# A change to a kernel

A Trainium2 kernel in raw Bass. Each change is traced through the code before it is run; then its result is given, and at the end why.

## The inputs

From the reference program:

~~~python
D_MODEL = 1024
BATCH = 1
SEQ = 1024
DEPTH = 1
DEC_BATCH = 8
DEC_SEQ = 4
PAST_LEN = 256
PAGE_SIZE = 128
HEAD_DIM = 64
N_HEADS = D_MODEL // HEAD_DIM
H_A = N_HEADS // 2
H_B = N_HEADS - H_A
KVH_B = 2
GROUP_B = H_B // KVH_B
IDX_HEADS = 8
IDX_DIM = 64
PATTERNS = ((128, 1), (512, 4), (2048, 16))
MAX_WINDOW = 2048
BAND = 128
TOPK_MAX = 256
QBLOCK = 128
ROPE_THETA = 500000.0
ROPE_DIM = HEAD_DIM // 4
D_FF = -(-8 * D_MODEL // (3 * 256)) * 256
EPS = 1e-6
PROJ_SIZES = (H_A * HEAD_DIM, H_A * HEAD_DIM, H_A * HEAD_DIM,
              H_B * HEAD_DIM, KVH_B * HEAD_DIM, KVH_B * HEAD_DIM,
              IDX_HEADS * IDX_DIM, IDX_DIM, IDX_HEADS)
PROJ_WIDTH = sum(PROJ_SIZES)
kernel_name = "hybrid_dilated_dsa_decoder_step"
_drawn_inputs = setup_inputs
def setup_inputs(seed: int = 0) -> dict:
    key = jax.random.key(seed)
    ks = jax.random.split(key, 24)
    f32 = jnp.float32
    n_pages = PAST_LEN // PAGE_SIZE
    n_pool = (5 * DEC_BATCH * n_pages + 3) // 4
    win_buf = min(MAX_WINDOW, PAST_LEN)
    nrm = lambda k, shape, scale=1.0: jax.random.normal(k, shape, f32) * scale
    gain = lambda k, shape: 1.0 + 0.02 * jax.random.normal(k, shape, f32)
    perm = jax.random.permutation(ks[8], n_pool)
    page_table = perm[:DEC_BATCH * n_pages].reshape(DEC_BATCH, n_pages).astype(jnp.int32)
    return {
        "x_prompt": nrm(ks[0], (BATCH, SEQ, D_MODEL)),
        "x_sample": nrm(ks[1], (DEC_BATCH, DEC_SEQ, D_MODEL)),
        "state_win_k": nrm(ks[2], (DEPTH, DEC_BATCH, win_buf, H_A, HEAD_DIM)),
        "state_win_v": nrm(ks[3], (DEPTH, DEC_BATCH, win_buf, H_A, HEAD_DIM)),
        "cache_k": nrm(ks[4], (DEPTH, n_pool, PAGE_SIZE, KVH_B, HEAD_DIM)),
        "cache_v": nrm(ks[5], (DEPTH, n_pool, PAGE_SIZE, KVH_B, HEAD_DIM)),
        "cache_idx_k": nrm(ks[6], (DEPTH, n_pool, PAGE_SIZE, IDX_DIM)),
        "page_table": page_table,
        "c_prompt": nrm(ks[7], (BATCH, D_MODEL)),
        "c_sample": nrm(ks[9], (DEC_BATCH, D_MODEL)),
        "w_ada": nrm(ks[10], (DEPTH, D_MODEL, 6 * D_MODEL), 0.5 * D_MODEL ** -0.5),
        "b_ada": nrm(ks[11], (DEPTH, 6 * D_MODEL), 0.02),
        "norm1_g": gain(ks[12], (DEPTH, D_MODEL)),
        "w_in": nrm(ks[13], (DEPTH, D_MODEL, PROJ_WIDTH), D_MODEL ** -0.5),
        "q_norm_a": gain(ks[14], (DEPTH, HEAD_DIM)),
        "k_norm_a": gain(ks[15], (DEPTH, HEAD_DIM)),
        "q_norm_b": gain(ks[16], (DEPTH, HEAD_DIM)),
        "k_norm_b": gain(ks[17], (DEPTH, HEAD_DIM)),
        "w_out": nrm(ks[18], (DEPTH, D_MODEL, D_MODEL), D_MODEL ** -0.5),
        "norm2_g": gain(ks[19], (DEPTH, D_MODEL)),
        "w_gate_up": nrm(ks[20], (DEPTH, D_MODEL, 2 * D_FF), D_MODEL ** -0.5),
        "w_down": nrm(ks[21], (DEPTH, D_FF, D_MODEL), D_FF ** -0.5),
    }
def setup_inputs(seed=0):
    import zlib
    import numpy as np
    out = dict(_drawn_inputs(seed))
    spreads = {}
    factors = {'norm1_g': 2.882,
     'q_norm_a': 8.0,
     'k_norm_a': 3.037,
     'q_norm_b': 8.0,
     'k_norm_b': 2.856,
     'norm2_g': 8.0}
    for name, (base, spread) in spreads.items():
        noise = np.random.default_rng([zlib.crc32(name.encode()), seed]).standard_normal(out[name].shape)
        drawn = base * np.exp(spread * noise) if base else spread * noise
        out[name] = __import__('jax').numpy.asarray(drawn.astype(out[name].dtype))
    for name, factor in factors.items():
        out[name] = (out[name] * factor).astype(out[name].dtype)
    return out
~~~

## The kernel

This version passes the check below. Parts that the changes do not touch are left out, as marked.

~~~python
from contextlib import ExitStack
import numpy as np
import concourse.bass as bass
from concourse import mybir
F32 = mybir.dt.float32
F32R = mybir.dt.float32r
BF16 = mybir.dt.bfloat16
U32 = mybir.dt.uint32
U8 = mybir.dt.uint8
I32 = mybir.dt.int32
ALU = mybir.AluOpType
ACT = mybir.ActivationFunctionType
AX = mybir.AxisListType
P = 128
D = 1024
KD = D // P
SEQ = 1024
NSEQ = 8
TSEQ = 4
NSAMP = NSEQ * TSEQ
TOK = SEQ + NSAMP
THIRD = TOK // 3
NTILE = SEQ // P
HD = 64
PAST = 256
NEWW = PAST + NSAMP
DFF = 2816
NF = DFF // P
EPS = 1e-6
NEG = -1e30
TOPK = 256
TOPK_S = (PAST + TSEQ) // 4
WCH = 256
IDXT = list(range(2, NTILE))
ROPE_H = 8
QA, KA, VA, QB, KB, VB, IQ, IK, IW, PROJ = 0, 512, 1024, 1536, 2048, 2176, 2304, 2816, 2880, 2888
PERS_END = 20480
# ... lines 38 to 103 left out
def build(nc, A):
    T = Tensors(nc)
    ctx = ExitStack()
    with ctx:
        def sem(name):
            return ctx.enter_context(nc.semaphore(name))
        bank = [ctx.enter_context(nc.psum_tensor(f"bank{b}", [P, 512], F32)) for b in range(4)]
        wide = [ctx.enter_context(nc.psum_tensor(f"wide{b}", [P, 1024], F32)) for b in range(2)]
        ident = T.at("ident", [P, P], F32, 0)
# ... lines 113 to 117 left out
        mask_b = T.at("mask_b", [P, 36 * P], BF16, T.end)
        pers = T.end
        assert pers <= PERS_END, pers
        moff = [P * (i * (i + 1) // 2) for i in range(NTILE)]
        S = dict(T=T, sem=sem, bank=bank, wide=wide, ident=ident, causal=causal, ones=ones, modT=modT,
                 vecT=vecT, mask_sb=mask_sb, mask_b=mask_b, moff=moff, pers=pers)
# ... lines 124 to 129 left out
    sem = S["sem"]
# ... lines 131 to 142 left out
    S.update(qn=qn, kn=kn, qst=qst, kst=kst, lst=lst, mask_a=mask_a, qS=qS, kH=kH, kL=kL)
    S.update(mask_in=sem("mask_in"), q_in=[sem(f"q_in{r}") for r in range(2)],
             kv_in=[sem(f"kv_in{r}") for r in range(2)], q_hi=sem("q_hi"), q_lo=sem("q_lo"), k_hi=sem("k_hi"),
             k_lo=sem("k_lo"), filled=sem("filled"), act_out=sem("act_out"), dve_out=sem("dve_out"))
def front(nc, A, S):
    T, sem, bank, wide = S["T"], S["sem"], S["bank"], S["wide"]
    ident, causal, ones, modT, vecT = S["ident"], S["causal"], S["ones"], S["modT"], S["vecT"]
    mask_sb, mask_b, moff = S["mask_sb"], S["mask_b"], S["moff"]
    ROWS = 6
# ... lines 152 to 167 left out
    rs = T.at("rs", [P, ROWS, 4], F32, T.end)
# ... lines 169 to 191 left out
    UB = T.end
    ubuf = T.at("ubuf", [P, ROWS, WCH], F32, UB)
# ... lines 194 to 196 left out
    LB = T.end
# ... lines 198 to 211 left out
    width = [(i + 1) * P for i in IDXT] + [NEWW]
    ioff = [sum(width[:a]) for a in range(7)]
    sco = T.at("sco", [P, sum(width)], F32, T.end)
# ... lines 215 to 232 left out
    sig = T.at("sig", [P, sum(width)], F32, LB)
# ... lines 234 to 240 left out
    BITS = 31
# ... lines 242 to 268 left out
    units = [(c, t) for c in range(len(proj)) for t in range(NTILE + 1)]
    NIDX = 3 * (NTILE + 1)
# ... lines 271 to 273 left out
    def unit_bank(u):
        return bank[u % 2] if u < NIDX else late_bank[(u - NIDX) % 4]
    START = ["x0", "x1", "x2", "small", "x3", "x4", "ada0", "x5", "x6", "ada1", "x7", "x8", "ada2", "rs", "ada3",
# ... lines 277 to 281 left out
    FIRST_TURN_AT = 6
    EARLY_SPLIT = 2
# ... lines 284 to 289 stand in the diff
        return kind(u) in ("qa", "ka", "qb", "kv")
    def roped(u):
        return normed(u) or kind(u) in ("iq", "ik")
    def heads(u):
        return {"kv": 2, "ik": 1}.get(kind(u), 4)
    norm_before = [sum(normed(v) for v in range(u)) for u in range(len(units) + 1)]
    rope_before = [sum(roped(v) for v in range(u)) for u in range(len(units) + 1)]
    GAIN = {"qa": 0, "ka": 1, "qb": 2, "kv": 3}
    def stores(u):
        c, t = units[u]
        kd, col, _ = proj[c]
        rows = NSAMP if t == NTILE else P
        tok = slice(t * P, t * P + rows)
        r = []
        if kd in ("qa", "qb"):
            base = col - QA if kd == "qa" else 512 + col - QB
# ... lines 306 to 324 left out
    nst = [0] * len(units)
# ... lines 326 to 328 left out
        nst[u] = tot[u % ROWS]
# ... lines 330 to 354 left out
    pads = sem("pads_then_rows_then_selections")
# ... lines 356 to 362 left out
    unit_norm = sem("unit_norm")
    cand_ready = sem("cand_ready")
    wide_tally = sem("wide_tally")
    unit_rope = sem("unit_rope")
    unit_st = [sem(f"unit_st{r}") for r in range(ROWS)]
# ... lines 368 to 404 left out
    with nc.Block() as block:
# ... lines 406 to 469 left out
        def _(pe):
# ... lines 471 to 523 left out
            def sample_rows(n):
                c = proj_no[n]
                pe.wait_ge(raw_in[n % 3], 16 * (n // 3 + 1))
                pe.wait_ge(pads, 2)
# ... lines 528 to 532 left out
            def project(n, turns=()):
# ... lines 534 to 550 left out
                                               start=(p == 0 and k == 0), stop=(p == 2 and k == KD - 1))
                        mm.then_inc(ikf_mm, 1)
                for t in range(NTILE + 1):
# ... lines 554 to 559 stand in the diff
                        pe.wait_ge(unit_read, u - 1)
                    if order[n][0] == "ik":
                        rows = P if t < NTILE else NSAMP
                        pe.wait_ge(ikf_out, min(2, (t * P + rows - 1) // THIRD) + 1)
                        pe.transpose(bank[u % 2][0:rows, 0:P], ikF[:, t * P:t * P + rows], ident[:]).then_inc(unit_mm, 1)
                        continue
                    dst = unit_bank(u)[:, 0:w]
# ... lines 567 to 593 left out
            def turn_first_head(y):
                src = (S["qst"], S["kst"], S["lst"])[y]
                pe.wait_ge(S["q_lo"] if y == 0 else S["k_lo"], 1)
                for half in range(2):
                    if y:
                        pe.wait_ge(S["dve_out"] if half else S["act_out"], y)
# ... lines 600 to 722 left out
        def _(act):
            def turned(t):
                rows = P if t < NTILE else NSAMP
                act.wait_ge(x_tr, 2 * t + 1)
                act.activation(xT[:, 0:4, t * P:t * P + rows],
                               x_bank[t % 2][0][:, 0:512].rearrange("p (k n) -> p k n", k=4)[:, :, 0:rows],
                               ACT.Copy).then_inc(x_lowT, 1)
# ... lines 730 to 733 left out
            def ada_evac(a):
# ... lines 735 to 737 left out
                act.activation(modn[:, a % 2, :], ada_bank[a][0][:, 0:WCH], ACT.Copy).then_inc(ada_nat, 1)
            def ada_bias(a):
                act.wait_ge(ada_tr, a + 1)
                for j in range(2):
                    m = 2 * PART[a] + j
                    last = act.activation(modT[:, m, :], ada_bank[a][1][:, 9 * j:9 * j + 9], ACT.Identity,
                                          bias=vecT[:, m:m + 1])
                last.then_inc(ada_done, 1)
            def split_w(n):
# ... lines 747 to 755 left out
                act.activation(whi[:, c % 2, :, 0:w], raw[:, n % 3, :, 0:w], ACT.Copy).then_inc(whi_done, 1)
            def root(u):
                if u >= 0 and normed(u):
                    act.wait_ge(unit_read, u + 1)
                    act.activation(sd[:, u % ROWS, 0:heads(u)], ss[:, u % ROWS, 0:heads(u)], ACT.Sqrt,
                                   scale=1.0 / HD, bias=EPS).then_inc(sd_ready, 1)
            def unit(u):
                c, t = units[u]
                kd, col, w = proj[c]
                src = unit_bank(u)
                act.wait_ge(unit_mm, u + 1)
                if kd == "iq":
                    act.activation(iqn[:, t, col - IQ:col - IQ + 256], src[:, 0:256], ACT.Copy).then_inc(unit_read, 1)
                elif kd == "ik":
                    rows = P if t < NTILE else NSAMP
                    c0 = P - 8 - HD
                    act.activation(ikn[0:rows, t, :], src[0:rows, c0:c0 + HD], ACT.Copy)
# ... lines 773 to 781 stand in the diff
                            last = act.activation(usq[:, u % 4, cols], src[:, cols], ACT.Square,
                                                  accum_out=ss[:, u % ROWS, h:h + 1])
                    last.then_inc(unit_read, 1)
            for step in START:
                if step[0] == "x":
                    turned(int(step[1:]))
# ... lines 788 to 790 left out
                elif step == "rs":
                    act.wait_ge(x_ss, NTILE + 1)
                    for rows, c0, c1 in ((P, 0, NTILE), (NSAMP, NTILE, NTILE + 1)):
                        act.activation(xss[0:rows, 1, c0:c1], xss[0:rows, 0, c0:c1], ACT.Sqrt, scale=1.0 / D,
                                       bias=EPS).then_inc(x_ss, 1)
# ... lines 796 to 804 left out
            for th in range(3):
                cols = slice(th * THIRD, min((th + 1) * THIRD, SEQ))
                if th == 2:
                    act.wait_ge(scaled_x, 4)
                    act.activation(xhi[:, :, SEQ:TOK], xnorm[:, :, SEQ:TOK], ACT.Copy).then_inc(xhi_done, 1)
                for k in range(KD):
                    act.wait_ge(xn_ready, th * KD + k + 1)
                    act.activation(xhi[:, k, cols], xnorm[:, k, cols], ACT.Identity,
                                   bias=modT[:, k, 0:1]).then_inc(xhi_done, 1)
            split_w(base + 1)
            def iq_high(h):
                if h >= 2:
                    act.wait_ge(tr_fill, 4 + 2 * (h - 1))
                act.activation((qst[:, h % 2] if h else q0st)[:, :, 0, :], iqn[:, 2:NTILE, h * HD:(h + 1) * HD],
                               ACT.Copy).then_inc(iq_hi, 1)
            def copy_out(x):
                act.wait_ge(tr_fill, x + 1)
                if x < 4:
                    dst = (ikH, ikL)[x // 2][:, (x % 2) * 512:(x % 2) * 512 + 512]
                    act.activation(dst, bank[2 + x % 2][:], ACT.Copy).then_inc(tr_out, 1)
# ... lines 825 to 881 left out
            def load_first_head():
                for r in range(ROWS):
                    act.wait_ge(unit_st[r], 16 * max(nst[u] for u in range(NIDX, NIDX + 3 * (NTILE + 1)) if u % ROWS == r))
# ... lines 885 to 893 left out
            def tally_wide(q):
                act.wait_ge(cand_ready, q + 1)
                for a in (4, 5):
                    last = act.activation(tally[:, ioff[a] - ioff[4]:ioff[a] - ioff[4] + width[a]], sig[:, ioff[a]:ioff[a] + width[a]], ACT.Sign,
                                          bias=cand[:, a:a + 1].bitcast(F32), accum_out=cnt[:, a:a + 1])
                last.then_inc(wide_tally, 1)
            def sample_relu():
# ... lines 901 to 909 stand in the diff
            ns = [n for n in range(ada_at + 3, len(order))]
            turns = []
            for n in ns:
                if n in ada_no:
# ... lines 914 to 916 left out
                    turns.append(ada_no[n])
                else:
# ... lines 919 to 921 left out
                    for t in range(NTILE + 1):
# ... lines 923 to 925 left out
                        if u == NIDX:
# ... lines 927 to 931 left out
                        if u >= len(units) - (NTILE + 1) + FIRST_TURN_AT:
                            y = t - FIRST_TURN_AT
                            for half, out in enumerate((S["act_out"], S["dve_out"])):
                                act.wait_ge(S["filled"], 2 * y + half + 1)
                                act.activation((S["qS"], S["kH"], S["kL"])[y][0][:, 512 * half:512 * half + 512],
                                               bank[2 + half][:], ACT.Copy).then_inc(out, 1)
                        if u == len(units) - (NTILE + 1) + FIRST_SPLIT_AT:
                            act.wait_ge(S["q_in"][0], 16)
                            act.activation(S["qst"][:, :, 0, :], S["qn"][0][:, :, 0:HD], ACT.Copy).then_inc(S["q_hi"], 1)
                            act.wait_ge(S["kv_in"][0], 16)
                            act.activation(S["kst"][:], S["kn"][0][:, :, 0:HD].unsqueeze(2)
                                           .to_broadcast([P, NTILE, 2, HD]), ACT.Copy).then_inc(S["k_hi"], 1)
                        if t == SAMPLE_AT + 1 and c < len(proj) - 1:
                            act.wait_ge(sx_mm, 2 + c - 2)
                            act.activation(samp[:, (c + 1) % 2, :], bank[3][:, WCH:2 * WCH],
                                           ACT.Copy).then_inc(sx_relu, 1)
                        if u >= len(units) - EARLY_MASKS:
                            put_mask(u - len(units) + EARLY_MASKS)
# ... lines 950 to 953 left out
                        if t == 1 and n + 1 == len(order):
                            load_first_head()
# ... lines 956 to 963 stand in the diff
            pool.memset(xhi[:, :, TOK:1152].bitcast(F32), 0.0)
            pool.memset(cT[:], 0.0)
            pool.memset(xlo[:, :, TOK:1152].bitcast(F32), 0.0).then_inc(pads, 1)
# ... lines 967 to 973 left out
            def split_half(n, half):
                c = proj_no[n]
                k = slice(4 * half, 4 * half + 4)
# ... lines 977 to 979 left out
                if half == 1:
# ... lines 981 to 985 left out
            def rotate(u):
                c, t = units[u]
                kd, col, w = proj[c]
                nh = heads(u)
# ... lines 990 to 995 left out
                if normed(u):
                    pool.wait_ge(unit_norm, norm_before[u] + 1)
# ... lines 998 to 1015 left out
                pool.tensor_tensor(x[:, :, 0:16], a_, b_, ALU.add).then_inc(unit_rope, 1)
# ... lines 1017 to 1039 left out
            pool.tensor_tensor(ll[:], ikn[:, 0:NTILE, :].unsqueeze(2).to_broadcast([P, NTILE, 2, HD]),
# ... lines 1041 to 1044 left out
            for u in range(18 + 3, NIDX):
                rotate(u)
            pool.wait_ge(unit_rope, rope_before[NIDX])
            pool.dma_start(A["ik_p"][0, 0].rearrange("(t p) d -> p t d", p=P), ikn[:, 0:NTILE, :]).then_inc(ik_out, 16)
            pool.dma_start(A["ik_s"][0].rearrange("n t d -> (n t) d"), ikn[0:NSAMP, NTILE, :]).then_inc(ik_out, 16)
            ns = [n for n in range(ada_at + 3, len(order)) if n not in ada_no]
            for h in range(8):
                if h:
# ... lines 1053 to 1061 stand in the diff
            pool.wait_ge(sx_tr, 3)
            pool.tensor_tensor(xsamp[:], xhi[:, :, SEQ:TOK].bitcast(F32), xlo[:, :, SEQ:TOK].bitcast(F32),
                               ALU.add).then_inc(pads, 1)
            for q, n in enumerate(ns):
                c = proj_no[n]
                for t in range(NTILE + 1):
                    u = c * (NTILE + 1) + t
                    if roped(u):
                        rotate(u)
# ... lines 1071 to 1078 stand in the diff
                        pool.wait_ge(S["k_hi"], 1)
# ... lines 1080 to 1087 stand in the diff
            def link(ins):
                chain[0] += 1
                ins.then_inc(dve, 1)
            def joined():
                v.wait_ge(dve, chain[0])
            def turned(t):
# ... lines 1094 to 1098 left out
            def ada_bias(a):
# ... lines 1100 to 1102 left out
                v.tensor_tensor(modT[:, m:m + 2, :], ada_bank[a][1][:, 0:18].rearrange("p (j n) -> p j n", j=2),
                                vecT[:, m:m + 2].unsqueeze(2).to_broadcast([P, 2, 9]),
                                ALU.add).then_inc(ada_done, 1)
            def factors():
# ... lines 1107 to 1116 left out
                for n, src, c0, c1 in ((4, wide[1], 0, 512), (NTILE, wide[1], 512, SEQ), (NTILE + 1, bank[2], SEQ, TOK)):
                    v.wait_ge(rstd_mm, n)
                    off = 0 if c0 == SEQ else c0
                    v.tensor_copy(rstd[:, c0:c1], src[:, off:off + c1 - c0]).then_inc(rstd_done, 1)
# ... lines 1121 to 1127 left out
            for step in START:
                if step[0] == "x":
                    turned(int(step[1:]))
                elif step == "small":
                    v.wait_ge(small_t, 9)
                    v.wait_ge(pads, 1)
# ... lines 1134 to 1233 left out
            def tiles():
                for a in range(7):
                    rows = NSAMP if a == 6 else P
                    yield a, rows, ioff[a], width[a]
            steps = []
# ... lines 1239 to 1264 left out
            def orient(first, last):
# ... lines 1266 to 1277 left out
                if last == 7:
                    v.memset(up[:], 0.0).then_inc(cand_ready, 1)
# ... lines 1280 to 1286 left out
            def decide(b):
                v.wait_ge(wide_tally, BITS - b)
# ... lines 1289 to 1294 left out
                if b:
                    v.tensor_scalar(cand[:], cand[:], 1 << (b - 1), None, ALU.bitwise_xor).then_inc(cand_ready, 1)
                    v.wait_ge(cand_ready, BITS + 1 - b)
            def next_up():
# ... lines 1299 to 1304 left out
                for a in (4, 5):
                    o, w = ioff[a], width[a]
                    link(v.tensor_scalar(junk[:, joff[a]:joff[a] + w], sig[:, o:o + w], flag[:, a:a + 1], 0.0, ALU.is_ge, ALU.add,
                                         accum_out=cnt[:, a:a + 1]))
            def thresholds():
# ... lines 1310 to 1316 left out
                link(v.tensor_tensor(up[:], up[:], c[:, 4:6], ALU.add))
                joined()
                link(v.tensor_tensor(flag[:], c, sgn[:], ALU.mult))
# ... lines 1320 to 1326 stand in the diff
                link(v.tensor_scalar(sco[0:r, o:o + w], sco[0:r, o:o + w], flag[0:r, a:a + 1], 0.0, ALU.is_gt, ALU.add,
                                     accum_out=cnt[0:r, a:a + 1]))
                link(v.tensor_tensor_scan(sig[0:r, o:o + w], selE[0:r, 0:w], selE[0:r, 0:w], 0.0,
                                          ALU.add, ALU.bypass))
                joined()
                link(v.tensor_tensor(kp[0:r, a:a + 1], tk[0:r, 0, a:a + 1], cnt[0:r, a:a + 1], ALU.subtract))
# ... lines 1333 to 1347 stand in the diff
                while steps and n_steps - len(steps) < -(-n_steps * (slot + 1) // n_slots):
                    steps.pop(0)()
            def scale(u):
                if u >= NIDX and normed(u):
                    nh = heads(u)
# ... lines 1353 to 1360 stand in the diff
                    for t in range(NTILE + 1):
# ... lines 1362 to 1368 stand in the diff
VALUES_AHEAD = (1, 2, 5, 6)
def attention(nc, A, S):
    T, sem, bank, wide = S["T"], S["sem"], S["bank"], S["wide"]
    ident, mask_b, moff = S["ident"], S["mask_b"], S["moff"]
# ... lines 1373 to 1384 left out
    qS.append(T.at("qS1", [P, SEQ], F32R, SLOT0 + 4 * KD * WCH))
    kH.append(T.at("kH1", [P, SEQ], F32R, T.end))
# ... lines 1387 to 1395 left out
    MIXER_A = T.end
# ... lines 1397 to 1400 left out
    qs = T.at("qs_s", [NSAMP, D], F32, MIXER_A)
    kpg = T.at("kpg", [P, NSEQ, KT, P], F32, T.end)
    knew = T.at("knew", [NSAMP, 512 + P], F32, S["pers"])
# ... lines 1404 to 1412 left out
    S.update(headsel2=headsel, pick2=pick, expand2=expand)
    vw = T.at("vw", [P, NSEQ, KT, 512], F32, PERS_END + 8 * KD * TOK + 5 * 1024)
    S.update(vw=vw, v_in=sem("s_v_in"))
    ld = sem("s_load")
    kv_pg = sem("s_kv_pages")
    S.update(loaded=MIXER_A, kpg=kpg, qs=qs, knew=knew, vnew=vnew, pages=pages, ld=ld, kv_pg=kv_pg)
# ... lines 1419 to 1485 left out
    fbank, after, group_after = [], [], {}
# ... lines 1487 to 1503 left out
        S[x] for x in ("mask_in", "q_in", "kv_in", "q_hi", "q_lo", "k_hi", "k_lo", "filled", "act_out", "dve_out")]
    st_copy = sem("st_copy")
    small_in = sem("pages_and_selections_in")
    S.update(small_in=small_in)
# ... lines 1508 to 1518 left out
    with nc.Block() as block:
        @block.sync
        def _(sp):
# ... lines 1522 to 1524 left out
            for p in range(NH // 2):
# ... lines 1526 to 1530 left out
                if p == 1:
                    for r in range(len(S["unit_st"])):
                        sp.wait_ge(S["unit_st"][r], 16 * S["st_total"][r])
# ... lines 1534 to 1575 left out
        @block.gpsimd
        def _(pool):
            pool.memset(pH[0][:, 3, 2, :].bitcast(F32), 0.0)
# ... lines 1579 to 1589 stand in the diff
                    pool.tensor_copy(kst[:], kn[r][:, :, cols].unsqueeze(2).to_broadcast([P, NTILE, 2, HD])
                                     ).then_inc(k_hi, 1)
            def high_v(h):
                if vbuild(h):
                    hi, _ = halves(h)
                    r, cols = ksrc(h)
                    wait_kv(pool, h)
# ... lines 1597 to 1606 stand in the diff
                    pool.tensor_tensor(lst[:], kn[r][:, :, cols].unsqueeze(2).to_broadcast([P, NTILE, 2, HD]),
                                       kst[:].bitcast(F32), ALU.subtract).then_inc(k_lo, 1)
            def low_v(h):
# ... lines 1610 to 1615 left out
            def widen(u):
                p, g = divmod(u, 2)
                pool.wait_ge(inverse, u + 1)
                if u:
                    pool.wait_ge(filled, fills.index(("r", (u - 1) // 2, (u - 1) % 2)) + 1)
                pool.tensor_copy(rexp[:], rinv[:, 2 * p:2 * p + 2, 4 * g:4 * g + 4]
# ... lines 1622 to 1629 stand in the diff
                    widen(h - 3)
                    widen(h - 2)
                high_v(h)
# ... lines 1633 to 1648 left out
        def _(pe):
# ... lines 1650 to 1655 left out
            def fill(x):
# ... lines 1657 to 1659 left out
                if kind == "p":
                    i = a % NTILE
                    last = min(4 * b + 4, i + 1)
# ... lines 1663 to 1679 left out
            def scores(n):
                h, i = divmod(n, NTILE)
                if i == 0:
                    last = head_fills[h][-1] + 1
# ... lines 1684 to 1694 left out
            def values(h, g, j):
                nj = 4 * g + 4
                if j == 0:
                    last = step_fills[NTILE * h + 4 * g + 3][-1] + 1
# ... lines 1699 to 1724 left out
        def _(act):
# ... lines 1726 to 1747 left out
            def stack_out(e, x):
                kind, h, half = fills[x]
# ... lines 1750 to 1756 left out
            for n in range(LAST):
# ... lines 1758 to 1760 left out
                if 1 <= n <= NSTEP:
# ... lines 1762 to 1766 left out
                    act.activation(prob[:, m % RING, 0:L], smx[:, m % 2, 0:L], ACT.Exp, scale=-1.0,
                                   bias=nmax[:, m % 4:m % 4 + 1],
# ... lines 1769 to 1779 left out
        def _(v):
# ... lines 1781 to 1811 left out
            for n in range(LAST):
                h, i = divmod(n, NTILE)
                if n < NSTEP:
# ... lines 1815 to 1819 left out
                    v.tensor_tensor_reduce(smx[:, n % 2, 0:L], wide[n % 2][:, 0:L], mask, -(HD ** -0.5), 3e38,
                                           ALU.add, ALU.min, nmax[:, n % 4:n % 4 + 1]).then_inc(s_max, 1)
# ... lines 1822 to 1828 left out
                for h, g, j in value_work[n]:
                    if j == 4 * g + 3:
                        hi, _ = halves(h)
                        v.wait_ge(o_low, 2 * h + g + 1)
                        v.tensor_tensor(oT[hi, h // 2, 512 * g:512 * g + 512], bank[g][hi, :], osum[hi, g, :],
                                        ALU.add).then_inc(o_out, 1)
def sample_attention(nc, A, S):
    T, sem, bank, wide = S["T"], S["sem"], S["bank"], S["wide"]
    ident, mask_sb, oT = S["ident"], S["mask_sb"], S["oT"]
    KT = PAST // P
    qs, knew, vnew, kpg, pages, ld, kv_pg = [S[x] for x in ("qs", "knew", "vnew", "kpg", "pages", "ld", "kv_pg")]
    ahi = T.at("ahi", [P, KD, TOK], F32R, PERS_END + 4 * KD * TOK)
    olo = T.at("olo", [P, KD, TOK], F32R, PERS_END)
    qa = T.at("qa_blk", [P, 4, NSEQ, 8, TSEQ], F32, PERS_END + 8 * KD * TOK)
    qb = T.at("qb_blk", [P, NSEQ, 8, TSEQ], F32, T.end)
# ... lines 1844 to 1848 left out
    pr = T.at("pr_s", [P, 4, NEWW], F32, T.end)
# ... lines 1850 to 1856 left out
    kTa = T.at("kTa", [P, 4, 4, NEWW], F32, T.end)
    kTb = T.at("kTb", [P, 4, NEWW], F32, T.end)
# ... lines 1859 to 1863 left out
    n_pool = A["cache_k"].shape[1]
    assert T.end <= S["loaded"]
    ldc = sem("s_consts")
    k_in = [sem(f"s_k_in{r}") for r in range(3)]
    zero = sem("s_zero")
    qt = sem("s_q_turned")
    qe = sem("s_q_placed")
    kt = sem("s_k_turned")
    ke = sem("s_k_placed")
    ke_a = sem("s_k_placed_act")
    mm_m = sem("s_mask_mm")
# ... lines 1875 to 1890 left out
    S.update(ahi=ahi, olo=olo, ow=ow, owh=owh, owl=owl, ow_in=ow_in, o_hi=o_hi, o_lo=o_lo, ow_hi=ow_hi, ow_lo=ow_lo)
    def third(t):
        return slice(t * THIRD, (t + 1) * THIRD)
    with nc.Block() as block:
        @block.sync
        def _(sp):
            def load_window(n):
                if n >= 3:
                    sp.wait_ge(kt, 2 + 3 * (n - 2))
# ... lines 1900 to 1915 left out
        def _(pool):
            pool.memset(qa[:], 0.0)
            pool.memset(qb[:], 0.0).then_inc(zero, 1)
# ... lines 1919 to 1933 left out
        def _(pe):
            pe.wait_ge(ld, S["n_ld"])
            for c in range(4):
                pe.transpose(bank[0][:, c * 32:c * 32 + 32], qs[:, c * P:(c + 1) * P], ident[0:NSAMP, 0:NSAMP])
            for c in range(4):
                mm = pe.transpose(bank[0][:, 128 + c * 32:160 + c * 32], qs[:, 512 + c * P:512 + (c + 1) * P],
                                  ident[0:NSAMP, 0:NSAMP])
            mm.then_inc(qt, 1)
            for c in range(5):
                mm = pe.transpose(bank[1][:, c * 32:c * 32 + 32], knew[:, c * P:(c + 1) * P], ident[0:NSAMP, 0:NSAMP])
            mm.then_inc(kt, 2)
            pe.wait_ge(small_in, 64)
            for g in range(2):
                pe.matmul(wide[g][:, 0:NEWW], expand[:, g, :], mask_sb[:], start=True, stop=True).then_inc(mm_m, 1)
            pe.wait_ge(kv_pg, 16 * KT * NSEQ)
            for n in range(NSEQ):
# ... lines 1950 to 1957 stand in the diff
                    for c in range(4):
# ... lines 1959 to 1964 stand in the diff
                if n % 4 < 3:
# ... lines 1966 to 1972 stand in the diff
                        pe.matmul(wide[g][32 * n4:32 * n4 + 32, 0:NEWW],
                                  qa[:, c, 4 * g + n4].rearrange("p h t -> p (h t)"),
                                  kTa[:, n4, c, :], start=(c == 0), stop=(c == 3))
                for n4 in range(4):
                    mm = pe.matmul(wide[g][32 * n4:32 * n4 + 32, 512:512 + NEWW],
                                   qb[:, 4 * g + n4].rearrange("p h t -> p (h t)"),
                                   kTb[:, n4, :], start=True, stop=True)
                mm.then_inc(sc, 1)
            def turn(q):
# ... lines 1982 to 1986 left out
                for a in range(3):
                    w = P if a < 2 else NSAMP
                    mm = pe.transpose(b[0:w, a * P:(a + 1) * P], pr[:, x, a * P:a * P + w], ident[:])
# ... lines 1990 to 2029 left out
        def _(act):
            def exponential(q):
                x = ORDER[q]
# ... lines 2033 to 2038 stand in the diff
            for n in range(NSEQ):
                act.wait_ge(kt, 4 + 3 * n)
                if n >= 4:
                    act.wait_ge(sc, 1)
                act.activation(kTa[:, n % 4, :, P:2 * P],
                               bank[3][:].rearrange("p (c n) -> p c n", c=4), ACT.Copy).then_inc(ke_a, 1)
                for k in (2 * (n % 4), 2 * (n % 4) + 1):
                    act.activation(ahi[:, k, third(n // 4)], oT[:, k, third(n // 4)], ACT.Copy).then_inc(o_hi, 1)
# ... lines 2047 to 2050 left out
            for d in range(2):
                act.wait_ge(ow_in[d], 16)
                act.activation(owh[:, d], ow[:, d], ACT.Copy).then_inc(ow_hi, 1)
        @block.vector
        def _(v):
            v.wait_ge(zero, 1)
# ... lines 2057 to 2074 stand in the diff
                g, c0 = x % 2, 512 * (x // 2)
                v.wait_ge(sc, 1 + g)
                if q == 0:
# ... lines 2078 to 2080 left out
                v.tensor_tensor_reduce(smx[:, x, :], wide[g][:, c0:c0 + NEWW], mask[:, x, :], -(HD ** -0.5), 3e38,
                                       ALU.add, ALU.min, nmax[:, x:x + 1]).then_inc(mx, 1)
# ... lines 2083 to 2088 left out
            def scaled(q):
# ... lines 2090 to 2093 left out
                if x < 2:
                    src = wide[g][:, 0:512].rearrange("p (h d) -> p h d", d=HD)
                    out = ob[:, x, :].rearrange("p (h d) -> p h d", d=HD)
                    heads = headsel[:].unsqueeze(2).to_broadcast([P, 8, HD])
                    v.scalar_tensor_tensor(out=out, in0=src, scalar=rsum[:, x:x + 1], in1=heads,
                                           op0=ALU.mult, op1=ALU.mult).then_inc(oe, 1)
                else:
                    for a in range(2):
                        src = wide[g][:, 512 + HD * a:512 + HD * a + HD].unsqueeze(1).to_broadcast([P, 4, HD])
                        out = ob[:, x, 256 * a:256 * a + 256].rearrange("p (h d) -> p h d", h=4)
                        heads = headsel[:, 4 * a:4 * a + 4].unsqueeze(2).to_broadcast([P, 4, HD])
                        last = v.scalar_tensor_tensor(out=out, in0=src, scalar=rsum[:, x:x + 1], in1=heads,
                                                      op0=ALU.mult, op1=ALU.mult)
                    last.then_inc(oe, 1)
            for n in range(NSEQ):
                v.wait_ge(kt, 3 + 3 * n)
                if n >= 4:
                    v.wait_ge(sc, 1)
                v.tensor_copy(kTa[:, n % 4, :, 0:P],
                              bank[2][:].rearrange("p (c n) -> p c n", c=4)).then_inc(ke, 1)
                v.wait_ge(kt, 2 + 3 * (n + 1))
                v.tensor_copy(kTb[:, n % 4, 0:PAST], bank[1][:, 0:PAST]).then_inc(ke, 1)
# ... lines 2116 to 2129 left out
def back(nc, A, S):
    T, sem, bank, wide = S["T"], S["sem"], S["bank"], S["wide"]
    ident, ones, modT, vecT, oT = S["ident"], S["ones"], S["modT"], S["vecT"], S["oT"]
# ... lines 2133 to 2201 left out
    with nc.Block() as block:
# ... lines 2203 to 2336 left out
        def _(act):
# ... lines 2338 to 2377 left out
            def normed_high(th, ks):
                cols = slice(th * THIRD, min((th + 1) * THIRD, SEQ))
                for k in ks:
                    act.wait_ge(xn_a, th * KD + k + 1)
                    act.activation(ahi[:, k, cols], xn[:, k, cols], ACT.Identity,
                                   bias=modT[:, 24 + k, 0:1]).then_inc(xn_hi, 1)
            def root(th):
                act.wait_ge(ssq, th + 1)
                act.activation(rstd[:, third(th)], pb[4 + th][:, 0:THIRD], ACT.Sqrt, scale=1.0 / D,
                               bias=EPS).then_inc(rs_a, 1)
# ... lines 2388 to 2460 left out
        def _(v):
# ... lines 2462 to 2505 left out
            def normed(th, ks):
                cols = slice(th * THIRD, min((th + 1) * THIRD, SEQ))
                for k in ks:
                    v.scalar_tensor_tensor(out=xn[:, k, cols], in0=x1[:, k, cols],
                                           scalar=sc2[:, k, 0:1], in1=rstd[:, cols],
                                           op0=ALU.mult, op1=ALU.mult).then_inc(xn_a, 1)
# ... lines 2512 to 2624 left out
~~~

## The check

Each version is built for the chip and then run in the instruction-level simulator with its race detector on. The run must end, and the outputs must be finite and agree with the reference within bounds. A version can fail by a data race, a semaphore race, a deadlock, NaN or inf, wrong values, a read of memory that it has not written, or a refusal by the build. The simulator fills memory that was never written with NaN and refuses most reads of bytes that still belong to an earlier tile.

## Change 1, to the kernel above

~~~diff
--- before.py
+++ after.py
@@ -284,6 +284,7 @@
     SPLIT_AT = 2
     SAMPLE_AT = 4
     EARLY_MASKS = 3
+    PICKS = (6, 0, 1, 2, 3, 4, 5)
     def kind(u):
         return proj[units[u][0]][0]
     def normed(u):
@@ -554,6 +555,8 @@
                     u = c * (NTILE + 1) + t
                     if u >= NIDX + 4:
                         pe.wait_ge(unit_read, u - 3)
+                        if normed(u - 4):
+                            pe.wait_ge(unit_norm, norm_before[u - 4] + 1)
                     elif u >= NIDX:
                         pe.wait_ge(unit_read, NIDX)
                     elif u >= 2:
@@ -773,9 +776,11 @@
                     act.activation(iw[0:rows, t, :], src[0:rows, P - 8:P], ACT.Copy,
                                    scale=float(8 ** -0.5 * HD ** -0.5)).then_inc(unit_read, 1)
                 else:
-                    if u - NIDX >= ROWS:
-                        act.wait_ge(unit_st[u % ROWS], 16 * nst[u - ROWS])
-                    last = act.activation(ubuf[:, u % ROWS, :], src[:, 0:256], ACT.Copy)
+                    if not normed(u) or heads(u) * HD < 256:
+                        if u - NIDX >= ROWS:
+                            act.wait_ge(unit_st[u % ROWS], 16 * nst[u - ROWS])
+                        c0 = heads(u) * HD if normed(u) else 0
+                        last = act.activation(ubuf[:, u % ROWS, c0:256], src[:, c0:256], ACT.Copy)
                     if normed(u):
                         for h in range(heads(u)):
                             cols = slice(h * HD, (h + 1) * HD)
@@ -901,9 +906,10 @@
                 for g in range(2):
                     act.wait_ge(sx_mm, g + 1)
                     act.activation(rlS[:, g, :], wide[1][:, 512 * g:512 * g + NEWW], ACT.Relu).then_inc(sx_relu, 1)
-            def put_mask(a):
+            def put_mask(y):
+                a = PICKS[y]
                 r, o, w = (NSAMP if a == 6 else P), ioff[a], width[a]
-                act.wait_ge(pads, 3 + a)
+                act.wait_ge(pads, 3 + y)
                 dst = mask_sb[:] if a == 6 else mask_b[:, moff[IDXT[a]]:moff[IDXT[a]] + w]
                 act.activation(dst, sig[0:r, o:o + w], ACT.Copy, scale=-NEG, bias=NEG)
             act.wait_ge(ik_out, 32)
@@ -956,8 +962,12 @@
             root(len(units) - 1)
             for a in turns:
                 ada_bias(a)
-            for a in range(EARLY_MASKS, 7):
-                put_mask(a)
+            for y in range(EARLY_MASKS, 6):
+                put_mask(y)
+            for half in range(2):
+                act.wait_ge(cand_ready, BITS + 8 + half)
+                o, m, w = ioff[5] + half * width[5] // 2, moff[IDXT[5]] + half * width[5] // 2, width[5] // 2
+                act.activation(mask_b[:, m:m + w], sig[:, o:o + w], ACT.Copy, scale=-NEG, bias=NEG)
         @block.gpsimd
         def _(pool):
             pool.memset(ones[:], 1.0)
@@ -1053,9 +1063,10 @@
                     iq_low(h)
                 if h == EARLY_SPLIT:
                     split_w(ns[0])
-            def selected(a):
+            def selected(y):
+                a = PICKS[y]
                 r, o, w = (NSAMP if a == 6 else P), ioff[a], width[a]
-                pool.wait_ge(cand_ready, BITS + 1 + a)
+                pool.wait_ge(cand_ready, BITS + 1 + y)
                 pool.tensor_tensor(sig[0:r, o:o + w], sig[0:r, o:o + w], sco[0:r, o:o + w], ALU.add).then_inc(pads, 1)
             pool.wait_ge(ik_out, 32)
             pool.wait_ge(ix_mm, 48)
@@ -1071,8 +1082,8 @@
                     if t in (SPLIT_AT, SPLIT_AT + 1) and q + 1 < len(ns):
                         split_half(ns[q + 1], t - SPLIT_AT)
                     if u == len(units) - (NTILE + 1) + FIRST_SPLIT_AT:
-                        for a in range(EARLY_MASKS):
-                            selected(a)
+                        for y in range(EARLY_MASKS):
+                            selected(y)
                         pool.wait_ge(S["q_hi"], 1)
                         pool.tensor_tensor(S["qst"][:, :, 1, :], S["qn"][0][:, :, 0:HD],
                                            S["qst"][:, :, 0, :].bitcast(F32), ALU.subtract).then_inc(S["q_lo"], 1)
@@ -1080,8 +1091,8 @@
                         pool.tensor_tensor(S["lst"][:], S["kn"][0][:, :, 0:HD].unsqueeze(2)
                                            .to_broadcast([P, NTILE, 2, HD]), S["kst"][:].bitcast(F32),
                                            ALU.subtract).then_inc(S["k_lo"], 1)
-            for a in range(EARLY_MASKS, 7):
-                selected(a)
+            for y in range(EARLY_MASKS, 6):
+                selected(y)
         @block.vector
         def _(v):
             chain = [0]
@@ -1320,7 +1331,9 @@
                 link(v.tensor_scalar(up[:], up[:], -1.0, None, ALU.mult))
                 joined()
                 link(v.tensor_tensor(flag[:, 4:6], up[:], sgn[:, 4:6], ALU.mult))
-            def select(a, r, o, w):
+            def select(y):
+                a = PICKS[y]
+                r, o, w = (NSAMP if a == 6 else P), ioff[a], width[a]
                 joined()
                 link(v.tensor_scalar(selE[0:r, 0:w], sco[0:r, o:o + w], flag[0:r, a:a + 1], None, ALU.is_equal))
                 joined()
@@ -1333,15 +1346,19 @@
                 joined()
                 v.scalar_tensor_tensor(out=sig[0:r, o:o + w], in0=sig[0:r, o:o + w], scalar=kp[0:r, a:a + 1],
                                        in1=selE[0:r, 0:w], op0=ALU.is_le, op1=ALU.mult).then_inc(cand_ready, 1)
-                v.wait_ge(cand_ready, BITS + 1 + a)
+                v.wait_ge(cand_ready, BITS + 1 + y)
+                if y == 6:
+                    for half in range(2):
+                        c = slice(o + half * w // 2, o + (half + 1) * w // 2)
+                        v.tensor_tensor(sig[:, c], sig[:, c], sco[:, c], ALU.add).then_inc(cand_ready, 1)
             steps += [causal_scores, lambda: count_positive(0, 3), lambda: count_positive(3, 5),
                       lambda: count_positive(5, 6), sample_row, signs, lambda: orient(0, 2), lambda: orient(2, 4),
                       lambda: orient(4, 5), lambda: orient(5, 7)]
             for b in range(BITS - 1, -1, -1):
                 steps += [count, lambda b=b: decide(b)]
             steps += [next_up, thresholds]
-            for args in tiles():
-                steps.append(lambda args=args: select(*args))
+            for y in range(7):
+                steps.append(lambda y=y: select(y))
             n_steps, n_slots = len(steps), NSLOT
             assert n_steps == NSTEPS
             def search(slot):
@@ -1353,8 +1370,11 @@
                     v.wait_ge(sd_ready, norm_before[u] + 1)
                     v.reciprocal(rs[:, u % ROWS, 0:nh], sd[:, u % ROWS, 0:nh]).then_inc(rs_done, 1)
                     v.wait_ge(rs_done, norm_before[u] + 1)
+                    if u - NIDX >= ROWS:
+                        v.wait_ge(unit_st[u % ROWS], 16 * nst[u - ROWS])
                     x = ubuf[:, u % ROWS, 0:nh * HD].rearrange("p (h d) -> p h d", d=HD)
-                    v.tensor_tensor(x, x, rs[:, u % ROWS, 0:nh].unsqueeze(2).to_broadcast([P, nh, HD]),
+                    raw_rows = unit_bank(u)[:, 0:nh * HD].rearrange("p (h d) -> p h d", d=HD)
+                    v.tensor_tensor(x, raw_rows, rs[:, u % ROWS, 0:nh].unsqueeze(2).to_broadcast([P, nh, HD]),
                                     ALU.mult).then_inc(unit_norm, 1)
             for n in range(ada_at + 3, len(order)):
                 if n in proj_no:
@@ -1362,7 +1382,8 @@
                         u = proj_no[n] * (NTILE + 1) + t
                         if u - NIDX >= SEARCH_FROM:
                             search(u - NIDX - SEARCH_FROM)
-                        scale(u - 1)
+                        scale(u - 2)
+            scale(len(units) - 2)
             scale(len(units) - 1)
             assert not steps
             joined()
@@ -1579,11 +1600,12 @@
             pool.memset(pL[0][:, 3, 2, :].bitcast(F32), 0.0)
             pool.memset(pH[1][:, 7, 2, :].bitcast(F32), 0.0)
             pool.memset(pL[1][:, 7, 2, :].bitcast(F32), 0.0).then_inc(zeroed, 1)
-            def highs(h):
+            def high_q(h):
                 wait_q(pool, h)
                 pool.wait_ge(filled, head_fills[h - 1][-1] + 1)
                 pool.tensor_copy(qst[:, :, 0, :], qn[(h // 2) % 2][:, :, HD * (h % 2):HD * (h % 2) + HD]
                                  ).then_inc(q_hi, 1)
+            def high_k(h):
                 if kbuild(h):
                     r, cols = ksrc(h)
                     wait_kv(pool, h)
@@ -1597,10 +1619,11 @@
                     if h >= 2:
                         pool.wait_ge(o_mm, 2 * (h - 1))
                     pool.tensor_copy(vS[:, h % 2, :, hi], vn[r][:, :, cols]).then_inc(v_hi, 1)
-            def lows(h):
+            def low_q(h):
                 pool.wait_ge(q_hi, h + 1)
                 pool.tensor_tensor(qst[:, :, 1, :], qn[(h // 2) % 2][:, :, HD * (h % 2):HD * (h % 2) + HD],
                                    qst[:, :, 0, :].bitcast(F32), ALU.subtract).then_inc(q_lo, 1)
+            def low_k(h):
                 r, cols = ksrc(h)
                 if kbuild(h):
                     pool.wait_ge(k_hi, kb_before[h] + 1)
@@ -1622,8 +1645,14 @@
                                  .rearrange("p h t -> p t h").unsqueeze(3).to_broadcast([P, 4, 2, HD])
                                  ).then_inc(widened, 1)
             for h in range(1, NH):
-                highs(h)
-                lows(h)
+                high_q(h)
+                if h == 1:
+                    low_q(h)
+                    high_k(h)
+                else:
+                    high_k(h)
+                    low_q(h)
+                low_k(h)
                 if h == 1:
                     low_v(0)
                 if h >= 3 and h % 2:
@@ -1950,8 +1979,8 @@
                 g = n // 4
                 pe.wait_ge(k_in[n % 3], 16 * (n // 3 + 1))
                 for a in range(KT):
-                    if a == 0:
-                        pe.wait_ge(ke, max(1, 2 * n))
+                    if n and a == 0:
+                        pe.wait_ge(ke, 2 * n)
                     elif n:
                         pe.wait_ge(ke_a, n)
                     b = bank[2 + a]
@@ -1959,6 +1988,8 @@
                         mm = pe.transpose(b[:, c * P:(c + 1) * P], kw[:, n % 3, a, c * P:(c + 1) * P], ident[:])
                     mm.then_inc(kt, 1)
                 pe.wait_ge(ke, 1 + 2 * n)
+                if n == 0:
+                    pe.wait_ge(qe, 2)
                 for a in range(KT):
                     mm = pe.transpose(bank[1][:, a * P:(a + 1) * P], kpg[:, n, a, :], ident[:])
                 mm.then_inc(kt, 1)
@@ -1966,7 +1997,7 @@
                     continue
                 pe.wait_ge(ke, 3 + 2 * n)
                 pe.wait_ge(ke_a, n + 1)
-                pe.wait_ge(qe, 1)
+                pe.wait_ge(qe, 2)
                 pe.wait_ge(me, 2)
                 for c in range(4):
                     for n4 in range(4):
@@ -2033,6 +2064,17 @@
                 act.wait_ge(mx, q + 1)
                 act.activation(pr[:, x, :], smx[:, x, :], ACT.Exp, scale=-1.0, bias=nmax[:, x:x + 1],
                                accum_out=lsum[:, x:x + 1]).then_inc(ex, 1)
+            act.wait_ge(zero, 1)
+            act.wait_ge(qt, 1)
+            for h in range(8):
+                c, half = h % 4, h // 4
+                act.activation(qb[HD * half:HD * half + HD, :, h, :],
+                               bank[0][HD * half:HD * half + HD, 128 + c * 32:160 + c * 32]
+                               .rearrange("p (n t) -> p n t", t=TSEQ), ACT.Copy)
+            act.wait_ge(kt, 2)
+            for r in range(4):
+                last = act.activation(kTb[:, r, PAST:NEWW], bank[1][:, 128:160], ACT.Copy)
+            last.then_inc(qe, 1)
             for g in range(2):
                 act.wait_ge(mm_m, g + 1)
                 act.activation(mask[:, 2 + g, :], wide[g][:, 0:NEWW], ACT.Copy).then_inc(me, 1)
@@ -2057,18 +2099,12 @@
             v.wait_ge(qt, 1)
             for h in range(8):
                 c, half = h // 2, h % 2
-                v.tensor_copy(qa[HD * half:HD * half + HD, c, :, h, :],
+                last = v.tensor_copy(qa[HD * half:HD * half + HD, c, :, h, :],
                               bank[0][HD * half:HD * half + HD, c * 32:c * 32 + 32].rearrange("p (n t) -> p n t", t=TSEQ))
-            for h in range(8):
-                c, half = h % 4, h // 4
-                last = v.tensor_copy(qb[HD * half:HD * half + HD, :, h, :],
-                                     bank[0][HD * half:HD * half + HD, 128 + c * 32:160 + c * 32]
-                                     .rearrange("p (n t) -> p n t", t=TSEQ))
             last.then_inc(qe, 1)
             v.wait_ge(kt, 2)
             for r in range(4):
-                v.tensor_copy(kTa[:, r, :, PAST:NEWW], bank[1][:, 0:128].rearrange("p (c n) -> p c n", c=4))
-                last = v.tensor_copy(kTb[:, r, PAST:NEWW], bank[1][:, 128:160])
+                last = v.tensor_copy(kTa[:, r, :, PAST:NEWW], bank[1][:, 0:128].rearrange("p (c n) -> p c n", c=4))
             last.then_inc(ke, 1)
             def largest(q):
                 x = ORDER[q]
~~~

### Trace

1. Hunks in order.
   - `PICKS` is added.
   - The PE unit loop gains a `unit_norm` wait.
   - ACT `unit` stops copying normed columns to `ubuf`.
   - `put_mask`, `selected` and `select` take an order index `y`. Tile 5's add moves from Pool to DVE in two halves (`sig`, `sco`, `cand_ready`, `mask_b`).
   - DVE `scale` reads the PSUM unit bank, waits on `unit_st`, and lags by two units.
   - Pool `highs`/`lows` are split into q and k parts.
   - Sample PE changes its `ke` and `qe` waits.
   - Sample ACT takes over `qb` and the tail of `kTb`, reading `bank[0]` and `bank[1]`. DVE keeps `qa` and the tail of `kTa`.

2. PSUM lifetime of a late unit. Is the bank overwritten before DVE reads it? The bank index is `(u - NIDX) % 4`. Unit NIDX+4 reuses the bank of NIDX. PE waits `unit_read, u - 3` and then `unit_norm, norm_before[u - 4] + 1`. That count is reached only when DVE's multiply of u-4 completes. For a va unit no DVE read exists and `unit_read` covers ACT's copy. For u from NIDX to NIDX+3 the old wait on `NIDX` remains. Closed.

3. ACT against DVE inside one unit bank. DVE waits `sd_ready`, which `root(u)` raises after `unit_read, u + 1`. All ACT reads of that bank are over by then, including the kv copy that precedes the squares. Closed.

4. Bytes of `ubuf`. For kv, `heads` is 2, so c0 = 128: ACT writes 128:256 and DVE writes 0:128. For va, c0 = 0 and ACT writes all 256. For 4-head normed units DVE writes 0:256. Each writer first waits `unit_st[u % ROWS]` for unit u-6, or has u-NIDX below 6. The left-out ACT waits at `u == NIDX` still precede DVE's first write through `sd_ready`. The sample tile has all 128 bank rows available to read: units of full tiles before it wrote all rows of the same bank.

5. Small buffers that lost ACT's `unit_st` wait. Can `ss`, `sd` or `rs` in slot u%6 be rewritten too early? At u-2, PE waited for `unit_norm` of u-6, if normed. ACT's `unit(u)` waits `unit_mm, u + 1`, issued later by PE. The finished multiply of u-6 implies its `sd` and `rs` reads are over, and that its `root` has read `ss`. The chain reaches all three. Closed.

6. Deadlock through the lag. PE at u needs `scale(u-4)`, which DVE runs at step u-2; it needs `root(u-4)`, hence `unit_mm` of u-4, earlier on PE. The last two scales run after the loop, and ACT calls `root(len(units) - 1)`. A `decide` also waits for `wide_tally`. The ACT placement of those calls is left out. A tally belonging to DVE step v would have to sit behind ACT `unit(v+2)` to close a cycle, and nothing printed shows that.

7. New DVE wait on `unit_st`, with Pool blocked in `selected`. Index units are 27 and all units 108, so the last projection starts at 99. There are 10+62+2+7 = 81 steps. `select(2)` is the 77th, a few slots before the end, before or near u = 103. The last `scale` call before it that waits on `unit_st` is for unit 89 and needs the store of unit 83. Pool has rotated every roped unit before blocking. PE's first turn comes near 105. No cycle appears.

8. Selection counts. `cand_ready` gets 1 from the memset and 30 from b = 30..1, so 31 = BITS. `select(y)` brings 32+y, matching `BITS + 1 + y`; y = 6 brings 38. The two halves bring 39 and 40, matching ACT's `BITS + 8 + half`. On `pads`, the memset and `xsamp` give 2, and `selected(y)` gives 3+y. At y = 5 that is 8, and `put_mask(5)` waits for 8. Nothing waits for a ninth.

9. Tile 5 halves. Width is 1024, so the DVE slices are o..o+512 and o+512..o+1024; ACT reads the same, into `moff[7]` and `moff[7]+512`. Before the add, `sco`'s update was covered by `joined()` and `sig` by `cand_ready` 38. Picking sample tile 6 first reuses `selE` on 32 rows; tile 0 then writes all 128 rows before reading. Step count stays at 81.

10. Attention Pool. `high_q` still waits for `head_fills[h - 1][-1] + 1` before anything rewrites `qst`, `kst` or `lst`. For h = 1 the order is q high, q low, k high, k low; for others only the function boundary changed. `low_q` waits `q_hi, h + 1` and `low_k` waits on `k_hi`. PE's later waits still name increments that Pool reaches without depending on head h's own fills.

11. Sample PE. At n = 0 the old `ke` wait vanishes before writes to `bank[2]` and `bank[3]`. The earlier transposes here use only `bank[0]` and `bank[1]`, and the masks use `wide`. Earlier block users have finished. Before `bank[1]` is overwritten, PE waits `ke, 1` (DVE's tail read) and `qe, 2`. `qe` gets one increment from DVE and one from ACT, so 2 needs both. For n = 7 the `ke` waits before the transposes are 14, then 15, matching 2+2·6 and 3+2·6.

12. Sample ACT. It waits `zero`, `qt` and `kt, 2`, all produced before PE's first new wait on `qe`, so PE and ACT do not block each other. `qb` was zeroed by Pool before `zero`; head h = 5 writes partitions 64:128 from c = 1, the old mapping. `kTb[:, r, PAST:NEWW]` is disjoint from DVE's `0:PAST`. Score matmuls wait `qe, 2`, so both pieces are present.

13. Remaining question: DVE reads `bank[0]` columns 0:128 while ACT reads 128:256, on the same quadrants with no order. `bank[1]` is shared likewise. The Trainium skill's page on PSUM says a read against a read on one bank × quadrant also raises a collision on the chip. So this is a real hazard on silicon. The check here is a simulator with a race detector. No write takes part in the pair, so it fails only if the detector counts two reads. That is not settled by the printed text.

14. Ranking. The first possible fault is the concurrent ACT/DVE read of `bank[0]`, certain to be unordered but perhaps not counted. The second is a hidden tally placement behind step 6. Every write-against-read pair closed. The riskiest new access, DVE's read of `unit_bank(u)`, is closed by `pe.wait_ge(unit_norm, norm_before[u - 4] + 1)`. The forecast is a pass, with a PSUM conflict as the main alternative.

Verdict before the run: it passes the check (chance of passing: 72 in 100).

### Result

The version failed with a data race.

~~~text
PsumBankConflict: PSUM bank conflict (core 0): DVE READ(bank0) and the earlier Activation READ(bank0) both use PSUM bank 0, partitions 0-31, and nothing orders them: the earlier instruction is Activation instruction #1052 and engine DVE is only synchronized with Activation instructions through #1051.
Prior Instruction I-13425 : ACT Activation wait:S[s_q_turned]>=1 out=[dt.float32@qb_blk_12842_set:[[256, 64], [32, 8], [1, 4]]] in=[dt.float32@bank0_set+128:[[512, 64], [1, 32]], 0, 1, 0] func=ActivationFunctionType.Copy 
Current Instruction I-13494 : DVE TensorCopy wait:S[s_q_turned]>=1 out=[dt.float32@qa_blk_12841_set:[[1024, 64], [32, 8], [1, 4]]] in=[dt.float32@bank0_set:[[512, 64], [1, 32]]] 
~~~

## Trying a fix

Step 13 found this: ACT #1052 (I-13425, `bank0` from +128, into `qb`) and DVE I-13494 (`bank0` from 0, into `qa`) both wait only `s_q_turned` >= 1. ACT must follow DVE's `qe`; step 13's `bank[1]` pair likewise needs DVE's `ke`.

~~~diff
--- before.py
+++ after.py
@@ -2067,4 +2067,5 @@
             act.wait_ge(zero, 1)
             act.wait_ge(qt, 1)
+            act.wait_ge(qe, 1)
             for h in range(8):
                 c, half = h % 4, h // 4
@@ -2073,4 +2074,5 @@
                                .rearrange("p (n t) -> p n t", t=TSEQ), ACT.Copy)
             act.wait_ge(kt, 2)
+            act.wait_ge(ke, 1)
             for r in range(4):
                 last = act.activation(kTb[:, r, PAST:NEWW], bank[1][:, 128:160], ACT.Copy)
~~~

ACT's own `qe` increment follows its wait, so only DVE can supply the first. DVE's first `ke` follows all four tail reads, and its later ones come from the same engine. DVE needs nothing from ACT before either, so no cycle forms; PE still waits for `qe` 2 before rewriting `bank[1]`. No count changes. What remains is a later conflict that this stop hid, in lines partly left out; a pass is likely. Chance of passing: 87 in 100.

The patched version passed the check.

The pass confirms that ordering ACT's reads behind DVE's, through `qe` for `bank[0]` and `ke` for `bank[1]`, satisfies the check; it was not run on a chip. The patch cures the fault and keeps the copies on ACT. It gives up the overlap of the two engines' query copies and of their tail copies. The `bank[1]` wait was not tested alone, so no run proves that hunk by itself. Both engines also wait for `zero`, so `s_q_turned` is not their only wait; Pool raises `zero`, and it orders neither reader after the other.

## Why change 1 failed

A wait that two readers share on their producer orders each behind the producer and neither behind the other; bank and quadrant decide, not columns. Before the change DVE alone made the `qa` and `qb` copies and the tail copies of `kTa` and `kTb`, in its own order.

A chip could be harmed whenever the two reads overlap in time: the Trainium skill's PSUM page measured ScalarE-read with VectorE-read on one bank and quadrant, disjoint columns included, as `PSUM_COLLISION` with mostly wrong data in the readers.

The trace in hindsight. Step 13 found the pair and its quadrants, cited the page that makes it a collision, and left the outcome open: "it fails only if the detector counts two reads". The check's text does not name PSUM bank conflicts, but the message shows that the simulator counts reads against reads too.

Step 14 named this pair as the first possible fault, yet ranked a pass above a hazard that it called certain to be unordered.

Step 7 has an unsupported number: `select(2)` is the 77th of 81 steps, as stated, but "near u = 103" rests on `SEARCH_FROM` and `NSLOT`, whose values are not printed. Step 6's hidden tally fault did not show: the failing run got past those calls to `sample_attention`, and the patched version passed.

To carry over. When copies out of one PSUM bank are split between ScalarE and VectorE, check bank and 32-partition quadrant for every pair, reads against reads and disjoint columns included. A wait that both engines share on the producer orders neither reader after the other.
